# A change to a kernel

A Trainium2 kernel in Tile. Each change is traced through the code before it is run; then its result is given, and at the end why.

## The inputs

From the reference program:

~~~python
D_MODEL = 1024
BATCH = 1
SEQ = 1024
DEPTH = 2
DEC_BATCH = 1
DEC_SEQ = 1024
PAST_LEN = 128
N_EVEN = (DEPTH + 1) // 2
N_ODD = DEPTH // 2
EPS = 1e-5
D_SSD = D_MODEL
SSD_HEAD_DIM = 64
SSD_HEADS = D_SSD // SSD_HEAD_DIM
SSD_GROUPS = 2
SSD_STATE = 64
SSD_CHUNK = 128
D_CONV = 5
CONV_CH = D_SSD + 2 * SSD_GROUPS * SSD_STATE
D_ATT = D_MODEL
DA_HEAD_DIM = 64
DA_HEADS = D_ATT // (2 * DA_HEAD_DIM)
Q_BLOCK = 128
N_BUCKETS = 32
MAX_DISTANCE = 128
IN_AB = D_SSD + CONV_CH + 2 * SSD_HEADS + 4 * D_ATT
D_AB = D_SSD + D_ATT
D_S5 = D_MODEL
S5_GROUP = 16
S5_GROUPS = D_S5 // S5_GROUP
S5_STATE = 64
IN_C = 2 * D_S5
kernel_name = 'hybrid_ssd_diffattn_s5_encoder'
_first_inputs = setup_inputs
_narrow_inputs = setup_inputs
~~~

The reference program's inputs, by name, type and shape:

~~~text
x_prompt: float32 [1, 1024, 1024]
x_sample: float32 [1, 1024, 1024]
norm_w: float32 [2, 1024]
final_norm_w: float32 [1024]
rel_bias: float32 [32, 8]
w_in_ab: float32 [1, 1024, 6432]
conv_w: float32 [1, 5, 1280]
conv_b: float32 [1, 1280]
ssd_dt_bias: float32 [1, 2, 16]
ssd_A_log: float32 [1, 2, 16]
ssd_D: float32 [1, 16]
ssd_norm_w: float32 [1, 1024]
diff_lambda: float32 [1, 4, 64]
diff_subln_w: float32 [1, 128]
w_out_ab: float32 [1, 2048, 1024]
w_in_c: float32 [1, 1024, 2048]
s5_lambda_re: float32 [1, 2, 64, 64]
s5_lambda_im: float32 [1, 2, 64, 64]
s5_log_dt: float32 [1, 2, 64]
s5_B_re: float32 [1, 64, 64, 16]
s5_B_im: float32 [1, 64, 64, 16]
s5_C_re: float32 [1, 2, 64, 16, 64]
s5_C_im: float32 [1, 2, 64, 16, 64]
s5_D: float32 [1, 1024]
w_glu: float32 [1, 1024, 1024]
b_glu: float32 [1, 1024]
w_out_c: float32 [1, 1024, 1024]
~~~

## The kernel

This version passes the check below. Parts that the changes do not touch are left out, as marked.

~~~python
import math
from contextlib import ExitStack, contextmanager
import numpy as np
import concourse.bass as bass
import concourse.bacc as bacc
import concourse.tile as tile
from concourse import mybir
from concourse.bass_utils import run_bass_kernel_spmd
from concourse.masks import make_identity
F32 = mybir.dt.float32
F32R = mybir.dt.float32r
BF16 = mybir.dt.bfloat16
I32 = mybir.dt.int32
AF = mybir.ActivationFunctionType
AL = mybir.AluOpType
AX = mybir.AxisListType
PSUM = bass.MemoryType.PSUM
DRAM = bass.MemoryType.DRAM
S = 1024
D = 1024
NT = 8
H_SSD = 16
H_ATT = 8
EPS = 1e-5
VPRIO = 1000000
EVD, EVS = 5, 7
SLATE = 400
EB, ACOMB = 4, 2
HFAST = True
WB, WR = 18, 4
TOPL = 2048
Z0, X0, DT0, Q0, K0, V0, G0 = 0, 1024, 2304, 2336, 3360, 4384, 5408
BUCKET_EDGES = (8, 12, 16, 23, 32, 46, 64, 91)
def bucket_onehot():
    rel = np.arange(-1023, 1024)
    n = np.abs(rel)
    b = np.where(n < 8, n, 7 + sum((n >= e).astype(np.int64) for e in BUCKET_EDGES))
    b = b + np.where(rel > 0, 16, 0)
    oh = np.zeros((32, TOPL), np.float32)
    oh[b, np.arange(2047)] = 1.0
    return oh
class Kern:
    def __init__(self, ctx, tc, ins, outs):
        self.ctx, self.tc, self.nc = ctx, tc, tc.nc
        self.i = ins
        self.outs = outs
        self.n = 0
        self.queue = []
        self.dram = ctx.enter_context(tc.tile_pool(name="dram", bufs=1, space=DRAM))
        self.const = ctx.enter_context(tc.tile_pool(name="const", bufs=1))
        self.wp = ctx.enter_context(tc.tile_pool(name="wp", bufs=1))
        self.ap_ = ctx.enter_context(tc.tile_pool(name="actp", bufs=1))
        self.io = ctx.enter_context(tc.tile_pool(name="io", bufs=1))
        self.ps = ctx.enter_context(tc.tile_pool(name="ps", bufs=1, space=PSUM))
    def nm(self, p):
        self.n += 1
        return f"{p}_{self.n}"
    def dt_(self, shape, name, dt=F32):
        return self.dram.tile(shape, dt, tag=name, name=name)
    def ct(self, shape, name, dt=F32):
        return self.const.tile(shape, dt, tag=name, name=name)
    def psq(self):
        return self.ps.tile([128, 512], F32, tag="q", name=self.nm("q"), bufs=3)
    def psv(self):
        return self.ps.tile([128, 512], F32, tag="pv", name=self.nm("pv"), bufs=1)
    def pst(self):
        return self.ps.tile([128, 512], F32, tag="tr", name=self.nm("tr"), bufs=2)
    def psd(self):
        t = self.cur["ps"]
        return self.ps.tile([128, 512], F32, tag=t, name=self.nm(t), bufs=2)
    def hot(self):
        return self.tc.high_priority(offset=0)
    @contextmanager
    def stream(self, vec, pool=None, bufs=0):
        old = getattr(self, "cur", None)
        self.cur = dict(ps="tr" if vec else "dn", px="v" if vec else "p", ev=(pool, bufs))
        if vec:
            with self.tc.high_priority(offset=VPRIO):
                yield
        else:
            yield
        self.cur = old
    def dma(self, out, in_):
        self.nc.sync.dma_start(out=out, in_=in_)
    def mm(self, out, l, r, start, stop):
        self.nc.tensor.matmul(out, lhsT=l, rhs=r, start=start, stop=stop)
    def tt(self, out, a, b, op, eng=None):
        (eng or self.nc.vector).tensor_tensor(out=out, in0=a, in1=b, op=op)
    def stt(self, out, a, sc, b, op0, op1):
        self.nc.vector.scalar_tensor_tensor(out=out, in0=a, scalar=sc, in1=b, op0=op0, op1=op1)
    def ts(self, out, a, s1, op0, s2=None, op1=None):
        if op1 is None:
            self.nc.vector.tensor_scalar(out=out, in0=a, scalar1=s1, scalar2=None, op0=op0)
        else:
            self.nc.vector.tensor_scalar(out=out, in0=a, scalar1=s1, scalar2=s2, op0=op0, op1=op1)
    def act(self, out, in_, func=AF.Copy, **kw):
        self.nc.scalar.activation(out=out, in_=in_, func=func, **kw)
    def tp(self, out, in_, n=128):
        self.nc.tensor.transpose(out, in_, self.ident[:n, :n])
    C4 = dict(ab=2, E=3, G=2, x=2, y=4)
    def c4(self, sp, tag, shape=(128, 1024)):
        n = int(np.prod(shape[1:]))
        t = sp.tile([128, 1028 if tag == "ab" else 1024], F32, tag=tag, name=self.nm(tag), bufs=self.C4[tag])
        t = t[:shape[0], :n]
        if len(shape) == 3:
            t = t.rearrange("p (a b) -> p a b", b=shape[2])
        return t
    def rsqrt(self, pool, src, n, mul, add, extra=None, tag="rs", fast=False):
        nc = self.nc
        tag = self.cur["px"] + tag
        x = pool.tile([128, n], F32, tag=tag + "x", name=self.nm("rsx"), bufs=2)
        i_ = pool.tile([128, n], I32, tag=tag + "i", name=self.nm("rsi"), bufs=2)
        y = pool.tile([128, n], F32, tag=tag + "y", name=self.nm("rsy"), bufs=2)
        u = pool.tile([128, n], F32, tag=tag + "u", name=self.nm("rsu"), bufs=2)
# ... lines 115 to 129 left out
        for _ in range(3):
# ... lines 131 to 137 left out
    def setup(self):
# ... lines 139 to 141 left out
        def mask(name, cm, pat, base):
            t = self.ct([128, 128], name)
            nc.gpsimd.affine_select(out=t, in_=self.ones, pattern=[[pat, 128]], channel_multiplier=cm,
                                    base=base, compare_op=AL.is_ge, fill=0.0)
            return t
# ... lines 147 to 174 left out
        with self.tc.tile_pool(name="lam", bufs=1) as p:
            lq = p.tile([128, 4, 64], F32, tag="lq", name="lq")
            self.dma(lq, i["diff_lambda"].rearrange("o a b -> o (a b)").to_broadcast([128, 256]))
            pr = p.tile([128, 2, 64], F32, tag="pr", name="lpr")
            self.tt(pr, lq[:, 0::2, :], lq[:, 1::2, :], AL.mult)
            sm = p.tile([128, 2], F32, tag="sm", name="lsm")
# ... lines 181 to 185 left out
    def setup_bias(self, pool):
        nc = self.nc
        oh = pool.tile([32, TOPL], F32, tag="oh", name="oh")
        self.dma(oh, self.i["onehot"])
        rb = pool.tile([32, 8], F32, tag="rb", name="rb")
        self.dma(rb, self.i["rel_bias"])
        bh = pool.tile([8, TOPL], F32, tag="bh", name="bh")
# ... lines 193 to 203 left out
    def tick(self):
        if self.queue:
            self.queue.pop(0)()
    def load_w(self, w, c0, k0=0):
        hi, lo = [], []
        for k in range(8):
            raw = self.wp.tile([128, 512], F32, tag="raw", name=self.nm("raw"), bufs=WR)
            self.dma(raw, w[k0 + k * 128:k0 + k * 128 + 128, c0:c0 + 512])
            h = self.wp.tile([128, 512], F32R, tag="whl", name=self.nm("wh"), bufs=WB)
            l = self.wp.tile([128, 512], F32R, tag="whl", name=self.nm("wl"), bufs=WB)
            self.act(h, raw)
            self.tt(l, raw, h.bitcast(F32), AL.subtract, self.nc.gpsimd)
            hi.append(h)
            lo.append(l)
        return hi, lo
    def slots(self):
        return [[None, None], [None, None]]
    def slot(self):
        return tuple(self.ap_.tile([128, 4, 512], F32R, tag="act", name=self.nm("ac"), bufs=8)
                     for _ in range(2))
    def load_half(self, sl, th, hf):
        for kq in range(2):
            a = self.slot()
            for n, part in enumerate(a):
                self.dma(part.bitcast(F32), th[n, hf][4 * kq:4 * kq + 4].rearrange("k p t -> p k t"))
            sl[kq][hf] = a
    def load_slots(self, th):
        sl = self.slots()
        for hf in range(2):
            self.load_half(sl, th, hf)
        return sl
    def store_T(self, th, t, kq, hl):
        c = slice((t % 4) * 128, (t % 4) * 128 + 128)
        for n in range(2):
            self.dma(th[n, t // 4][4 * kq:4 * kq + 4, :, c].rearrange("k p t -> p k t"), hl[n].bitcast(F32))
    def store_split(self, src, th, t, kq, scale=1.0, wcol=None):
        hl = [self.ev(F32R).rearrange("p (k t) -> p k t", t=128) for _ in range(2)]
        self.tr_split2(src, hl[0], hl[1], slice(0, 128), scale, wcol)
        self.store_T(th, t, kq, hl)
    def mm_fm(self, out, sl, w, cb, hf):
        hi, lo = w
        c = slice(cb * 128, cb * 128 + 128)
        for k in range(8):
            ah, al = sl[k // 4][hf]
            wh, wl = hi[k][:, c], lo[k][:, c]
            self.mm(out, wh, ah[:, k % 4, :], k == 0, False)
            self.mm(out, wh, al[:, k % 4, :], False, False)
            self.mm(out, wl, ah[:, k % 4, :], False, k == 7)
    def mm_tm(self, out, sl, w, t):
        hi, lo = w
        c = slice((t % 4) * 128, (t % 4) * 128 + 128)
        for k in range(8):
            ah, al = sl[k // 4][t // 4]
            wh, wl = hi[k], lo[k]
            self.mm(out, ah[:, k % 4, c], wh, k == 0, False)
            self.mm(out, ah[:, k % 4, c], wl, False, False)
            self.mm(out, al[:, k % 4, c], wh, False, k == 7)
    def tr_split(self, src, kq, hi, lo, cols):
        p = self.pst().rearrange("p (k t) -> p k t", t=128)
        for k in range(4):
            self.tp(p[:, k, :], src[:, (kq * 4 + k) * 128:(kq * 4 + k) * 128 + 128])
        self.split(p, hi[:, :, cols], lo[:, :, cols])
    def split(self, p, hi, lo, scale=1.0):
        self.act(hi, p, AF.Copy, scale=scale)
        if scale == 1.0:
            self.tt(lo, p, hi.bitcast(F32), AL.subtract)
        else:
            self.stt(lo, p, scale, hi.bitcast(F32), AL.mult, AL.subtract)
    def sumsq(self, x, acc, j=None):
        if j is None:
            j = self.io.tile([128, x.free_size()], BF16, tag=self.cur["px"] + "junk", name=self.nm("junk"), bufs=1)
        self.act(j, x, AF.Square, accum_out=acc)
    def small(self, n, tag="sm"):
        return self.io.tile([128, n], F32, tag=self.cur["px"] + tag, name=self.nm(tag), bufs=4)
    def tr_split2(self, src, hi, lo, cols, scale=1.0, wcol=None):
        p = self.psd().rearrange("p (k t) -> p k t", t=128)
        for k in range(4):
            self.tp(p[:, k, :], src[:, k * 128:k * 128 + 128])
        if wcol is None:
            self.split(p, hi[:, :, cols], lo[:, :, cols], scale)
        else:
            for k in range(4):
                w = wcol[:, k:k + 1]
                self.act(hi[:, k, cols], p[:, k, :], AF.Copy, scale=w)
                self.stt(lo[:, k, cols], p[:, k, :], w, hi[:, k, cols].bitcast(F32), AL.mult, AL.subtract)
    def norm_first(self, sl, x, nw, p):
        wb = p.tile([128, 1024], F32, tag="wb", name="wb", bufs=1)
        self.dma(wb, nw.unsqueeze(0).to_broadcast([128, 1024]))
        jk = p.tile([128, 1024], BF16, tag="jk", name="jk", bufs=1)
        for hf in range(2):
            a = [self.slot(), self.slot()]
            sl[0][hf], sl[1][hf] = a
            xt = p.tile([128, 4, 1024], F32, tag="xt", name=self.nm("xt"), bufs=2)
            ss = p.tile([128, 4], F32, tag="ss", name=self.nm("ss"), bufs=2)
            for t in range(4):
                r0 = (hf * 4 + t) * 128
                self.dma(xt[:, t, :], x[r0:r0 + 128, :])
                self.sumsq(xt[:, t, :], ss[:, t:t + 1], jk)
            r = self.rsqrt(p, ss, 4, 1.0 / D, EPS, fast=True)
            for t in range(4):
                for kq in range(2):
                    c = slice(kq * 512, kq * 512 + 512)
                    self.stt(xt[:, t, c], xt[:, t, c], r[:, t:t + 1], wb[:, c], AL.mult, AL.mult)
                    q = self.psq().rearrange("p (k t) -> p k t", t=128)
                    for k in range(4):
                        self.tp(q[:, k, :], xt[:, t, kq * 512 + k * 128:kq * 512 + k * 128 + 128])
                    o = slice(t * 128, t * 128 + 128)
                    self.split(q, a[kq][0][:, :, o], a[kq][1][:, :, o])
    def norm_rows(self, sl, rows, nw, r):
        def one(t):
            hf, c = t // 4, slice((t % 4) * 128, (t % 4) * 128 + 128)
            if t % 4 == 0:
                sl[0][hf], sl[1][hf] = self.slot(), self.slot()
            x = [self.ev(), self.ev()]
            for kq in range(2):
                self.dma(x[kq], rows(t)[:, kq * 512:kq * 512 + 512])
            rt = r(t)
            for kq in range(2):
                self.ts(x[kq], x[kq], rt, AL.mult)
                self.tr_split2(x[kq], sl[kq][hf][0], sl[kq][hf][1], c, wcol=nw[:, 4 * kq:4 * kq + 4])
        def first(t):
            with self.tc.high_priority(offset=VPRIO):
                one(t)
        return [lambda t=t: first(t) for t in range(8)]
    def ev(self, dt=F32):
        pool, bufs = self.cur["ev"]
        return pool.tile([128, 512], dt, tag="ev", name=self.nm("ev"), bufs=bufs)
    def silu2(self, p, out):
        th = self.ev()
        self.act(th, p, AF.Tanh, scale=0.5)
        self.stt(out, th, 1.0, p, AL.add, AL.mult)
    def scratch(self, s):
        d = {}
        for h in range(8):
            d["qq", h] = self.dt_([2, 128, 1024], f"qq{s}_{h}")
            d["ql", h] = self.dt_([128, 1024], f"ql{s}_{h}")
            d["kk", h] = self.dt_([2, 128, 1024], f"kk{s}_{h}")
        for nb in range(2):
            for n in ("vh", "vl", "g", "z"):
                d[n, nb] = self.dt_([8, 128, 512], f"{n}{s}_{nb}")
        for b in range(11):
            d["xr", b] = self.dt_([128, 1024], f"xr{s}_{b}")
        for a in range(2):
            d["u", a] = self.dt_([1024, 512], f"u{s}_{a}")
            d["zc", a] = self.dt_([1024, 512], f"zc{s}_{a}")
        for nb in range(2):
            d["x2", nb] = self.dt_([8, 128, 512], f"x2{s}_{nb}")
        for b in range(8):
            d["xs", b] = self.dt_([8, 128, 128], f"xs{s}_{b}")
        for n in ("ys", "ya", "hg", "yc"):
            d[n] = {(p, hf): self.dt_([8, 128, 512], f"{n}{s}_{p}{hf}") for p in range(2) for hf in range(2)}
        d["acs"] = self.dt_([2, 8, 16, 128], f"acs{s}")
        for c in range(7):
            d["hb", c] = self.dt_([128, 512], f"hb{s}_{c}")
        for t in range(8):
            d["x1a", t] = self.dt_([128, 1024], f"x1a{s}_{t}")
        x1 = self.dt_([1024, 1024], f"x1{s}")
        d["x1"] = x1
        for t in range(8):
            d["x1", t] = x1[t * 128:t * 128 + 128, :]
        d["h"] = [self.dt_([1024, 512], f"h{s}_{q}") for q in range(2)]
        return d
# ... lines 366 to 382 left out
    def conv(self, s, d, sp, x):
        dtT = x["dtT"] = self.c4(sp, "y", (32, 1024))
        self.dma(dtT, d["xr", 10][0:32])
        for b in (8, 9, 0, 1, 2, 3, 4, 5, 6, 7):
# ... lines 387 to 398 left out
            else:
                n = "BT" if b == 8 else "CT"
                o = x[n] = sp.tile([128, 1024], F32, tag=n, name=self.nm(n), bufs=1)
                oT = x["B"] = sp.tile([128, 8, 128], F32, tag="Bt", name=self.nm("Bt"), bufs=1) if b == 8 else x["B"]
            self.stt(o, th, 1.0, a, AL.add, AL.mult)
            if b != 9:
                for q in range(2):
                    p = self.pst().rearrange("p (k t) -> p k t", t=128)
                    for k in range(4):
                        c = (q * 4 + k) * 128
                        self.tp(p[:, k, :], o[:, c:c + 128])
                    self.act(oT[:, q * 4:q * 4 + 4, :], p)
                if b < 8:
                    self.dma(d["xs", b].rearrange("c p e -> p c e"), oT)
            yield 7.0
    def proj_qk(self, s, sl, d):
        w = self.i["w_in_ab"][0]
        for which, c0 in (("q", Q0), ("k", K0)):
            for blk in range(2):
                ww = self.load_w(w, c0 + blk * 512)
                for cb in range(4):
                    h = blk * 4 + cb
                    for hf in range(2):
                        p = self.psd()
                        self.mm_fm(p, sl, ww, cb, hf)
                        hi, lo = self.ev(F32R), self.ev(F32R)
                        with self.hot():
                            self.split(p, hi, lo, -0.125 if which == "q" else 1.0)
                        c = slice(hf * 512, hf * 512 + 512)
                        hb, lb = hi.bitcast(F32), lo.bitcast(F32)
                        if which == "q":
                            for m in range(2):
                                for r in range(2):
                                    self.dma(d["qq", h][m, r * 64:r * 64 + 64, c], hb[m * 64:m * 64 + 64])
                            self.dma(d["ql", h][:, c], lb)
                        else:
                            self.dma(d["kk", h][0, 0:64, c], hb[0:64])
                            self.dma(d["kk", h][1, 64:128, c], hb[64:128])
                            self.dma(d["kk", h][0, 64:128, c], lb[0:64])
                            self.dma(d["kk", h][1, 0:64, c], lb[64:128])
                        yield 5.2
    def proj_tm(self, s, sl, d, which, c0, nxt=None):
        w = self.i["w_in_ab"][0]
        for nb in range(2):
            ww = self.load_w(w, c0 + nb * 512)
            for t in range(8):
                p = self.psd()
                self.mm_tm(p, sl, ww, t)
                if which == "v":
                    hi, lo = self.ev(F32R), self.ev(F32R)
                    with self.hot():
                        self.split(p, hi, lo)
                    self.dma(d["vh", nb][t], hi.bitcast(F32))
                    self.dma(d["vl", nb][t], lo.bitcast(F32))
                else:
                    o = self.ev()
                    with self.hot():
                        self.silu2(p, o)
                    if which == "g":
                        o4 = o.rearrange("p (h e) -> p h e", e=128)
                        self.tt(o4, o4, self.subw.unsqueeze(1).to_broadcast([128, 4, 128]), AL.mult,
                                self.nc.gpsimd)
                    self.dma(d[which, nb][t], o)
                if nxt and nb == 1 and t >= 4:
                    nxt.pop(0)()
    def ssd_dt(self, x, d, sp):
        nc = self.nc
        SH = (128, 2, 8, 16)
        def t(n, shape=SH):
            return sp.tile(list(shape), F32, tag="dt_" + n, name=self.nm(n), bufs=1)
# ... lines 469 to 475 left out
        for dr in range(2):
# ... lines 477 to 482 left out
        self.act(ef, ef, AF.Exp, scale=-1.0)
# ... lines 484 to 494 left out
        for dr in range(2):
            self.tt(a[:, dr], dt[:, dr],
                    self.An[:, dr * 16:dr * 16 + 16].unsqueeze(1).to_broadcast([128, 8, 16]), AL.mult)
        ea, w, cd, acs = xb, e, t("cd", (128, 2, 8, 8)), t("acs")
        def sums(lf, lb):
            p = self.pst()
            for dr, l in ((0, lf), (1, lb)):
                self.mm(p[:, dr * 128:dr * 128 + 128], l, a[:, dr].rearrange("p c h -> p (c h)"), True, True)
            return p[:, 0:256]
# ... lines 504 to 508 left out
        for dr in range(2):
            self.tp(p[:, dr * 128:dr * 128 + 128], acs[:, dr].rearrange("p c h -> p (c h)"))
        self.act(aT[:, 0:256], p[:, 0:256])
        for dr in range(2):
# ... lines 513 to 518 left out
        for dr in range(2):
# ... lines 520 to 523 left out
    def load_x(self, d, c, sp):
        xc = self.c4(sp, "x", (128, 16, 64))
        for b in range(8):
            self.dma(xc[:, 2 * b:2 * b + 2, :].rearrange("p h e -> p (h e)"), d["xs", b][c])
        return xc
    def ssd_state(self, x, xc, c, dr, sp):
        xw = self.c4(sp, "y", (128, 16, 64))
        self.tt(xw, xc, x["w"][:, dr, c].unsqueeze(2).to_broadcast([128, 16, 64]), AL.mult)
        p = self.pst()
        for g in range(2):
            self.mm(p[64 * g:64 * g + 64, :], x["B"][:, c, 64 * g:64 * g + 64],
                    xw[:, 8 * g:8 * g + 8, :], True, True)
        return p
    def ssd(self, s, x, d, sp):
# ... lines 538 to 540 left out
        for c in range(7, 0, -1):
# ... lines 542 to 544 left out
            Hn = sp.tile([128, 8, 64], F32, tag="Hf", name=self.nm("Hb"), bufs=2)
# ... lines 546 to 555 left out
        for c in range(8):
            xc = self.load_x(d, c, sp)
            ct = slice(c * 128, c * 128 + 128)
            M = []
            for g in range(2):
                hs = slice(8 * g, 8 * g + 8)
                gr = slice(64 * g, 64 * g + 64)
                AB = []
# ... lines 564 to 568 left out
                E = AB[1]
# ... lines 570 to 576 left out
                P = sp.tile([128, 2, 128], F32, tag="P", name=self.nm("P"), bufs=1)
                self.tt(P[:, 0, :], cb[:, 0:128], self.UI, AL.mult)
                self.tt(P[:, 1, :], cb[:, 0:128], self.LI, AL.mult)
                G = []
# ... lines 581 to 593 left out
            if c < 7:
                Hbc = sp.tile([128, 8, 64], F32, tag="Hbl", name=self.nm("Hbl"), bufs=1)
# ... lines 596 to 618 left out
            if c < 7:
                p = self.ssd_state(x, xc, c, 0, sp)
                pv = p.rearrange("p (h e) -> p h e", e=64)
                Hn = sp.tile([128, 8, 64], F32, tag="Hf", name=self.nm("Hf"), bufs=2)
# ... lines 623 to 636 left out
    def ssd_out(self, ys, c, yf, zt, sp):
# ... lines 638 to 641 left out
        for kq in range(2):
            hl = [sp.tile([128, 4, 128], F32R, tag="yhl", name=self.nm("yhl"), bufs=2) for _ in range(2)]
# ... lines 644 to 652 left out
    def head(self, s, h, d, hp):
        nc = self.nc
        nb, hc = h // 4, slice((h % 4) * 128, (h % 4) * 128 + 128)
        Kt = {}
        for m in (1, 0):
            Kt[m] = hp.tile([128, 1024], F32R, tag="K", name=self.nm("K"), bufs=3)
            self.dma(Kt[m].bitcast(F32), d["kk", h][m])
        tk = self.tsk[h]
        V = {}
        for n in ("vh", "vl"):
            for q in range(2):
                v = hp.tile([128, 4, 128], F32R, tag="V", name=self.nm("V"), bufs=4)
                self.dma(v.bitcast(F32), d[n, nb][q * 4:q * 4 + 4, :, hc].rearrange("k p e -> p k e"))
                V[n, q] = v
        s0 = hp.tile([128, 8], F32, tag="s0", name=self.nm("s0"), bufs=2)
        for half in range(2):
            oall = hp.tile([128, 4, 128], F32, tag="oall", name=self.nm("oall"), bufs=2)
            ssq = hp.tile([128, 4], F32, tag="ssq", name=self.nm("ssq"), bufs=2)
            gt = hp.tile([128, 4, 128], F32, tag="gt", name=self.nm("gt"), bufs=2)
            w0 = 512 if half == 0 else 0
            Tb = hp.tile([128, 1408], F32, tag=f"Tb{half}", name=self.nm("Tb"), bufs=1)
            self.dma(Tb, bass.AP(tensor=tk.tensor, offset=tk.offset + 127 + w0, ap=[[TOPL - 1, 128], [1, 1408]]))
            self.dma(gt, d["g", nb][half * 4:half * 4 + 4, :, hc].rearrange("k p e -> p k e"))
            for blk in range(2):
                b = half * 2 + blk
                qc = slice(b * 256, b * 256 + 256)
                Q = []
                for m in range(2):
                    q = hp.tile([128, 256], F32R, tag=f"Q{m}", name=self.nm("Q"), bufs=2)
                    self.dma(q.bitcast(F32), d["qq", h][m, :, qc])
                    Q.append(q)
                Ql = hp.tile([128, 256], F32R, tag="Ql", name=self.nm("Ql"), bufs=2)
                self.dma(Ql.bitcast(F32), d["ql", h][:, qc])
                wT = {}
                for q in range(2):
                    for n in ("h", "l"):
                        wT[n, q] = hp.tile([128, 4, 256], F32R, tag="wT", name=self.nm("wT"), bufs=4)
                for t2 in range(2):
                    t = b * 2 + t2
                    cq = slice(t2 * 128, t2 * 128 + 128)
                    E = []
                    st = hp.tile([128, 8], F32, tag="st", name=self.nm("st"), bufs=4)
                    for m in (1, 0):
                        mr = slice(64 * m, 64 * m + 64)
                        e = hp.tile([128, 1024], F32, tag="e", name=self.nm("e"), bufs=EB)
                        x0 = 896 - 128 * t - w0
                        for kh in range(2):
                            sp = self.psq()
                            kc = slice(kh * 512, kh * 512 + 512)
                            self.mm(sp, Q[m][:, cq], Kt[m][:, kc], True, False)
                            self.mm(sp, Ql[mr, cq], Kt[m][mr, kc], False, True)
                            nc.vector.tensor_tensor_reduce(
                                out=e[:, kc], in0=sp, in1=Tb[:, x0 + kh * 512:x0 + kh * 512 + 512], op0=AL.add,
                                op1=AL.min, scale=1.0, scalar=3.0e38 if kh == 0 else st[:, m:m + 1],
                                accum_out=st[:, m:m + 1] if kh == 0 else st[:, 2 + m:3 + m])
# ... lines 708 to 731 left out
                oT = hp.tile([128, 256], F32, tag="oT", name=self.nm("oT"), bufs=1)
# ... lines 733 to 743 left out
    def head_out(self, ya, h, half, oall, ssq, s0, gt, hp):
        s2 = hp.tile([128, 4], F32, tag="s2", name=self.nm("s2"), bufs=2)
# ... lines 746 to 751 left out
        py = self.psv()
# ... lines 753 to 758 left out
    def flush(self):
        if self.pending is not None:
            next(self.pending, None)
    def out0(self, s, d, part, x, sl1=None):
        sl = self.load_slots(d[("ys", "ya")[part]])
        if part == 1:
            ss = self.io.tile([128, 2, 8], F32, tag="oss", name=self.nm("oss"), bufs=2)
            r = [None, None]
            nxt = self.norm_rows(sl1, lambda t: d["x1", t], self.nw[:, 1, :],
                                 lambda t: r[t // 4][:, t % 4:t % 4 + 1])
        for nb in range(2):
            c = slice(nb * 512, nb * 512 + 512)
            ww = self.load_w(self.i["w_out_ab"][0], nb * 512, part * 1024)
            for t in range(8):
# ... lines 773 to 792 left out
    def s5_setup(self, p):
        nc, i = self.nc, self.i
        def t(n, shape, dt=F32, bufs=1):
            return p.tile(list(shape), dt, tag="m_" + n, name=self.nm(n), bufs=bufs)
        def by_pair(src_ps, dst):
            for gp in range(2):
                for dr in range(2):
                    nc.vector.tensor_copy(
                        out=dst[64 * gp:64 * gp + 64, dr, :].rearrange("p (a b) -> p a b", a=2),
                        in_=src_ps[:, dr * 64:dr * 64 + 64].rearrange("p (a g b) -> p a g b", a=2, g=2)[:, :, gp, :])
# ... lines 803 to 813 left out
        st = t("st", (128, 2, 32))
# ... lines 815 to 819 left out
        def v():
            k[0] += 1
            return t(f"v{k[0]}", (128, 2, 32))
# ... lines 823 to 826 left out
        MG = 12582912.0
# ... lines 828 to 838 left out
        def poly(out, co):
            self.ts(out, q2, co[0], AL.mult)
            for c in co[1:]:
                self.stt(out, out, c, q2, AL.add, AL.mult)
# ... lines 843 to 846 left out
        for _ in range(2):
# ... lines 848 to 852 left out
        pw = [t("pwr", (128, 2, 32, 9)), t("pwi", (128, 2, 32, 9))]
# ... lines 854 to 859 left out
        for e in range(2, 9):
# ... lines 861 to 865 left out
            self.tt(t2, bi, ar, AL.mult)
            self.tt(pw[1][:, :, :, e], t1, t2, AL.add)
        self.a8 = self.ct([128, 2, 2, 2, 2, 16], "a8")
        for dr in range(2):
            for a in range(2):
                pr = slice(16 * a, 16 * a + 16)
                for x in range(2):
                    nc.vector.tensor_copy(out=self.a8[:, a, dr, 0, x], in_=pw[0][:, dr, pr, 8])
                nc.vector.tensor_copy(out=self.a8[:, a, dr, 1, 0], in_=pw[1][:, dr, pr, 8])
                self.ts(self.a8[:, a, dr, 1, 1], pw[1][:, dr, pr, 8], -1.0, AL.mult)
# ... lines 876 to 913 left out
        tb = t("tb", (128, 32, 16))
        for dr in range(2):
# ... lines 916 to 940 left out
        NP = 4
        for q in range(32 // NP):
            pr = slice(q * NP, q * NP + NP)
            G, Hm = {}, {}
            for dr in range(2):
                def pwk(x, lo, n, rev):
                    ap = pw[x][:, dr, pr, lo:lo + n]
                    if rev:
                        ap = ap[:, :, ::-1]
                    return ap.unsqueeze(3).to_broadcast([128, NP, n, 16])
# ... lines 951 to 989 left out
            for qq in range(NP // 2):
# ... lines 991 to 1002 left out
                if qi % 8 == 0:
                    KA = t("KA", (128, 8, 240), bufs=2)
                KS = KA[:, qi % 8]
# ... lines 1006 to 1039 left out
    def s5_in(self, s, a, d, sp):
        u = sp.tile([128, 32, 8, 16], F32, tag="u", name=self.nm("u"), bufs=1)
# ... lines 1042 to 1045 left out
        U = u.rearrange("p g t c -> p g (t c)")
# ... lines 1047 to 1053 left out
    def s5_state(self, s, a, U, sp):
        nc = self.nc
        X = sp.tile([128, 2, 2, 16, 129], F32, tag="X", name=self.nm("X"), bufs=1)
        nc.gpsimd.memset(X[:, :, 0, :, 0:1], 0.0)
        nc.gpsimd.memset(X[:, :, 1, :, 128:129], 0.0)
        for gi in range(16):
            if gi % 2 == 0:
                m2 = sp.tile([128, 2, 4, 128], F32, tag="mio", name=self.nm("mi"), bufs=3)
                self.dma(m2, self.MIN[8 * a + gi // 2])
            mi = m2[:, gi % 2]
            p = self.psq().rearrange("p (x c) -> p x c", c=128)
            for gp in range(2):
                for x in range(4):
                    self.mm(p[64 * gp:64 * gp + 64, x, :], mi[:, x, 64 * gp:64 * gp + 64], U[:, 16 * gp + gi, :],
                            True, True)
            for dr in range(2):
                self.act(X[:, :, dr, gi, (1 - dr):(1 - dr) + 128], p[:, 2 * dr:2 * dr + 2, :])
            yield 1.0
        ta = [sp.tile([128, 2, 2, 16], F32, tag=f"ta{dr}", name=self.nm("ta"), bufs=1) for dr in range(2)]
        for c in range(1, 128):
            for dr in range(2):
                new = X[:, :, dr, :, c + 1] if dr == 0 else X[:, :, dr, :, 127 - c]
                old = X[:, :, dr, :, c] if dr == 0 else X[:, :, dr, :, 128 - c]
                tb = ta[dr]
                self.tt(tb, old.unsqueeze(1).to_broadcast([128, 2, 2, 16]), self.a8[:, a, dr], AL.mult)
                self.tt(new, new, tb[:, 0], AL.add)
                self.tt(new, new, tb[:, 1, ::-1, :], AL.add)
            if c % 4 == 3:
                yield 3.0
        return X
    def s5_out(self, s, a, U, X, d, sp):
        hrow = d["h"][a].rearrange("(c t) f -> c t f", t=8)
        for q in range(2):
            hb = {}
            for q4 in range(2):
                ps = [self.psq(), self.psq()]
                for k in range(4):
                    gi = q * 8 + q4 * 4 + k
                    if k % 2 == 0:
                        mo = sp.tile([128, 2, 4, 128], F32, tag="mio", name=self.nm("mo"), bufs=3)
                        self.dma(mo, self.MOUT[4 * a + gi // 4][:, gi % 4:gi % 4 + 2])
                        tm = sp.tile([128, 2, 2, 128], F32, tag="tm", name=self.nm("tm"), bufs=2)
                        self.dma(tm, self.T[a][gi:gi + 2].rearrange("g k b c -> k g b c"))
                    for gp in range(2):
# ... lines 1098 to 1100 left out
                        for dr in range(2):
                            for ri in range(2):
                                self.mm(o, X[rr, ri, dr, gi, dr:dr + 128], mo[rr, k % 2, 2 * dr + ri, :], False,
                                        dr == 1 and ri == 1)
                for gp in range(2):
                    p = ps[gp]
# ... lines 1107 to 1129 left out
    def glu(self, s, d, big=None):
        sl = self.load_slots(d["hg"])
        ex = big or self.cur["ev"][0]
        ld = lambda: (ex.tile([128, 512], F32, tag="ld", name=self.nm("ld"), bufs=6) if big else self.ev())
        sy = None
        if big:
            sy = [[tuple(big.tile([128, 4, 512], F32R, tag="yc", name=self.nm("yc"), bufs=8) for _ in range(2))
                   for _ in range(2)] for _ in range(2)]
        late = []
        def store(y, t, nb):
            if big:
                c = slice((t % 4) * 128, (t % 4) * 128 + 128)
                self.tr_split2(y, sy[nb][t // 4][0], sy[nb][t // 4][1], c, 0.125)
            else:
                self.store_split(y, d["yc"], t, nb, 0.125)
        for nb in range(2):
# ... lines 1146 to 1166 left out
    def out1(self, s, d, out, sl=None):
        sl = sl or self.load_slots(d["yc"])
        rows = d["x1"].rearrange("(c t) f -> t c f", t=8)
        orow = out.rearrange("(c t) f -> t c f", t=8)
        ss = self.io.tile([128, 8, 2], F32, tag="fss", name=self.nm("fss"), bufs=2)
        fw = []
        for nb in range(2):
# ... lines 1174 to 1199 left out
    def result(g):
        while True:
            try:
                next(g)
            except StopIteration as e:
                return e.value
    @staticmethod
    def drain(g):
        for _ in g:
            pass
    def run(self):
        tc = self.tc
        xs = [self.i["x_prompt"][0], self.i["x_sample"][0]]
        d = [self.scratch(0), self.scratch(1)]
        def work(name, side="left"):
            return tc.tile_pool(name=name, bufs=1, side=side, reuse_waits="tile")
        def D0(s, sl, nxt=None):
            self.proj_fm(s, sl, d[s])
            for which, c0 in (("z", Z0), ("qk", 0), ("v", V0), ("g", G0)):
                if which == "qk":
                    self.drain(self.proj_qk(s, sl, d[s]))
                else:
                    self.proj_tm(s, sl, d[s], which, c0, nxt if which == "g" else None)
            self.queue += nxt or []
        @contextmanager
        def P(bufs, pool):
            with self.stream(False, pool, bufs):
                yield
        def V(name, f, bufs=0):
            with self.stream(True), work(name) as sp:
                self.cur["ev"] = (sp, bufs)
                f(sp)
        def ST(sp):
            self.setup_bias(sp)
        def MS(sp):
            self.drain(self.s5_setup(sp))
        def SS(s):
            def f(sp):
                x = {}
                self.drain(self.conv(s, d[s], sp, x))
                self.ssd_dt(x, d[s], sp)
                self.drain(self.ssd(s, x, d[s], sp))
            return f
        def HH(s):
            def f(sp):
                self.pending = None
                for h in range(8):
                    self.drain(self.head(s, h, d[s], sp))
                self.flush()
                self.flush()
            return f
        def S5(s):
            def f(sp):
                for a in range(2):
                    g = self.s5_in(s, a, d[s], sp)
                    U = self.result(g)
                    X = self.result(self.s5_state(s, a, U, sp))
                    self.drain(self.s5_out(s, a, U, X, d[s], sp))
            return f
        rx = self.ct([128, 8], "rx")
        def NR(sp):
            ss = sp.tile([128, 8], F32, tag="ss", name="ss1", bufs=1)
            for t in range(8):
                xt = sp.tile([128, 1024], F32, tag="x", name=self.nm("xt"), bufs=3)
                jk = sp.tile([128, 1024], BF16, tag="jk", name=self.nm("jk"), bufs=1)
                self.dma(xt, xs[1][t * 128:t * 128 + 128, :])
                self.sumsq(xt, ss[:, t:t + 1], jk)
            self.nc.vector.tensor_copy(out=rx, in_=self.rsqrt(sp, ss, 8, 1.0 / D, EPS, fast=True))
        def NF(sp):
            self.norm_first(sl0, xs[0], self.i["norm_w"][0], sp)
# ... lines 1270 to 1273 left out
        with tc.high_priority(offset=-SLATE):
            self.setup()
        V("nr", NR)
        with work("evd", "right") as ep:
            with P(EVD, ep):
                D0(0, sl0, self.norm_rows(sl1, lambda t: xs[1][t * 128:t * 128 + 128, :], self.nw[:, 0, :],
                                           lambda t: rx[:, t:t + 1]))
            V("bias", ST)
            V("msetup", MS)
            V("ssd0", SS(0))
# ... lines 1284 to 1304 left out
def build(nc, names_shapes, out_shapes):
    ins = {n: nc.dram_tensor(f"in_{n}_dram", sh, F32, kind="ExternalInput").ap() for n, sh in names_shapes}
    outs = [nc.dram_tensor(f"out_{i}_dram", sh, F32, kind="ExternalOutput").ap()
            for i, sh in enumerate(out_shapes)]
    with tile.TileContext(nc, schedule_with_timeline_sim=True) as tc:
        with ExitStack() as ctx:
            k = Kern(ctx, tc, ins, [o[0] for o in outs])
            k.run()
    return k
def kernel(**inputs):
    nc = bacc.Bacc("TRN2", target_bir_lowering=False, num_devices=1)
    arrays = {n: np.ascontiguousarray(a) for n, a in inputs.items()}
    arrays["onehot"] = bucket_onehot()
    build(nc, [(n, a.shape) for n, a in arrays.items()], [(1, S, D), (1, S, D)])
    nc.finalize()
    r = run_bass_kernel_spmd(nc, [{f"in_{n}_dram": a for n, a in arrays.items()}], core_ids=[0])
    return r.results[0]["out_0_dram"], r.results[0]["out_1_dram"]
~~~

## The check

Each version is built for the chip and then run in the instruction-level simulator with its race detector on. The run must end, and the outputs must be finite and agree with the reference within bounds. A version can fail by a data race, a semaphore race, a deadlock, NaN or inf, wrong values, a read of memory that it has not written, or a refusal by the build. The simulator fills memory that was never written with NaN and refuses most reads of bytes that still belong to an earlier tile. Tile gives a tile its slot at its first write; tiles of one tag take their slots in the order in which the code first writes them, while other ready work may be reordered; a deadlock over slots is found when the kernel is built.

## Change 1, to the kernel above

~~~diff
--- before.py
+++ after.py
@@ -238,7 +238,7 @@
             self.dma(th[n, t // 4][4 * kq:4 * kq + 4, :, c].rearrange("k p t -> p k t"), hl[n].bitcast(F32))
     def store_split(self, src, th, t, kq, scale=1.0, wcol=None):
         hl = [self.ev(F32R).rearrange("p (k t) -> p k t", t=128) for _ in range(2)]
-        self.tr_split2(src, hl[0], hl[1], slice(0, 128), scale, wcol)
+        self.tr_split2(src, hl[0], hl[1], slice(0, 128), scale, wcol, self.psv)
         self.store_T(th, t, kq, hl)
     def mm_fm(self, out, sl, w, cb, hf):
         hi, lo = w
@@ -275,17 +275,17 @@
         self.act(j, x, AF.Square, accum_out=acc)
     def small(self, n, tag="sm"):
         return self.io.tile([128, n], F32, tag=self.cur["px"] + tag, name=self.nm(tag), bufs=4)
-    def tr_split2(self, src, hi, lo, cols, scale=1.0, wcol=None):
-        p = self.psd().rearrange("p (k t) -> p k t", t=128)
+    def tr_split2(self, src, hi, lo, cols, scale=1.0, wcol=None, ps=None):
+        p = (ps or self.psd)().rearrange("p (k t) -> p k t", t=128)
         for k in range(4):
             self.tp(p[:, k, :], src[:, k * 128:k * 128 + 128])
         if wcol is None:
             self.split(p, hi[:, :, cols], lo[:, :, cols], scale)
         else:
-            for k in range(4):
-                w = wcol[:, k:k + 1]
-                self.act(hi[:, k, cols], p[:, k, :], AF.Copy, scale=w)
-                self.stt(lo[:, k, cols], p[:, k, :], w, hi[:, k, cols].bitcast(F32), AL.mult, AL.subtract)
+            q = src.rearrange("p (k t) -> p k t", t=128)
+            self.tt(q, p, wcol.unsqueeze(2).to_broadcast([128, 4, 128]), AL.mult)
+            self.act(hi[:, :, cols], q)
+            self.tt(lo[:, :, cols], q, hi[:, :, cols].bitcast(F32), AL.subtract, self.nc.gpsimd)
     def norm_first(self, sl, x, nw, p):
         wb = p.tile([128, 1024], F32, tag="wb", name="wb", bufs=1)
         self.dma(wb, nw.unsqueeze(0).to_broadcast([128, 1024]))
@@ -309,20 +309,25 @@
                         self.tp(q[:, k, :], xt[:, t, kq * 512 + k * 128:kq * 512 + k * 128 + 128])
                     o = slice(t * 128, t * 128 + 128)
                     self.split(q, a[kq][0][:, :, o], a[kq][1][:, :, o])
-    def norm_rows(self, sl, rows, nw, r):
+    def norm_rows(self, sl, rows, nw, r, ps=None):
+        x = {}
+        def load(t):
+            x[t] = [self.ev(), self.ev()]
+            for kq in range(2):
+                self.dma(x[t][kq], rows(t)[:, kq * 512:kq * 512 + 512])
         def one(t):
             hf, c = t // 4, slice((t % 4) * 128, (t % 4) * 128 + 128)
             if t % 4 == 0:
                 sl[0][hf], sl[1][hf] = self.slot(), self.slot()
-            x = [self.ev(), self.ev()]
             for kq in range(2):
-                self.dma(x[kq], rows(t)[:, kq * 512:kq * 512 + 512])
-            rt = r(t)
-            for kq in range(2):
-                self.ts(x[kq], x[kq], rt, AL.mult)
-                self.tr_split2(x[kq], sl[kq][hf][0], sl[kq][hf][1], c, wcol=nw[:, 4 * kq:4 * kq + 4])
+                self.ts(x[t][kq], x[t][kq], r(t), AL.mult)
+                self.tr_split2(x[t][kq], sl[kq][hf][0], sl[kq][hf][1], c, wcol=nw[:, 4 * kq:4 * kq + 4], ps=ps)
         def first(t):
             with self.tc.high_priority(offset=VPRIO):
+                if t == 0:
+                    load(t)
+                if t < 7:
+                    load(t + 1)
                 one(t)
         return [lambda t=t: first(t) for t in range(8)]
     def ev(self, dt=F32):
@@ -335,9 +340,8 @@
     def scratch(self, s):
         d = {}
         for h in range(8):
-            d["qq", h] = self.dt_([2, 128, 1024], f"qq{s}_{h}")
-            d["ql", h] = self.dt_([128, 1024], f"ql{s}_{h}")
-            d["kk", h] = self.dt_([2, 128, 1024], f"kk{s}_{h}")
+            for n in "qk":
+                d[n, h] = self.dt_([2, 128, 1024], f"{n}{s}_{h}")
         for nb in range(2):
             for n in ("vh", "vl", "g", "z"):
                 d[n, nb] = self.dt_([8, 128, 512], f"{n}{s}_{nb}")
@@ -348,8 +352,7 @@
             d["zc", a] = self.dt_([1024, 512], f"zc{s}_{a}")
         for nb in range(2):
             d["x2", nb] = self.dt_([8, 128, 512], f"x2{s}_{nb}")
-        for b in range(8):
-            d["xs", b] = self.dt_([8, 128, 128], f"xs{s}_{b}")
+        d["xs"] = self.dt_([8, 128, 8, 128], f"xs{s}")
         for n in ("ys", "ya", "hg", "yc"):
             d[n] = {(p, hf): self.dt_([8, 128, 512], f"{n}{s}_{p}{hf}") for p in range(2) for hf in range(2)}
         d["acs"] = self.dt_([2, 8, 16, 128], f"acs{s}")
@@ -409,7 +412,7 @@
                         self.tp(p[:, k, :], o[:, c:c + 128])
                     self.act(oT[:, q * 4:q * 4 + 4, :], p)
                 if b < 8:
-                    self.dma(d["xs", b].rearrange("c p e -> p c e"), oT)
+                    self.dma(d["xs"][:, :, b, :].rearrange("c p e -> p c e"), oT)
             yield 7.0
     def proj_qk(self, s, sl, d):
         w = self.i["w_in_ab"][0]
@@ -425,17 +428,8 @@
                         with self.hot():
                             self.split(p, hi, lo, -0.125 if which == "q" else 1.0)
                         c = slice(hf * 512, hf * 512 + 512)
-                        hb, lb = hi.bitcast(F32), lo.bitcast(F32)
-                        if which == "q":
-                            for m in range(2):
-                                for r in range(2):
-                                    self.dma(d["qq", h][m, r * 64:r * 64 + 64, c], hb[m * 64:m * 64 + 64])
-                            self.dma(d["ql", h][:, c], lb)
-                        else:
-                            self.dma(d["kk", h][0, 0:64, c], hb[0:64])
-                            self.dma(d["kk", h][1, 64:128, c], hb[64:128])
-                            self.dma(d["kk", h][0, 64:128, c], lb[0:64])
-                            self.dma(d["kk", h][1, 0:64, c], lb[64:128])
+                        self.dma(d[which, h][0, :, c], hi.bitcast(F32))
+                        self.dma(d[which, h][1, :, c], lo.bitcast(F32))
                         yield 5.2
     def proj_tm(self, s, sl, d, which, c0, nxt=None):
         w = self.i["w_in_ab"][0]
@@ -523,8 +517,7 @@
         x.update(dt=dt, acs=acs, ea=ea, w=w, cd=cd)
     def load_x(self, d, c, sp):
         xc = self.c4(sp, "x", (128, 16, 64))
-        for b in range(8):
-            self.dma(xc[:, 2 * b:2 * b + 2, :].rearrange("p h e -> p (h e)"), d["xs", b][c])
+        self.dma(xc.rearrange("p h e -> p (h e)"), d["xs"][c].rearrange("p b e -> p (b e)"))
         return xc
     def ssd_state(self, x, xc, c, dr, sp):
         xw = self.c4(sp, "y", (128, 16, 64))
@@ -656,7 +649,10 @@
         Kt = {}
         for m in (1, 0):
             Kt[m] = hp.tile([128, 1024], F32R, tag="K", name=self.nm("K"), bufs=3)
-            self.dma(Kt[m].bitcast(F32), d["kk", h][m])
+            k = d["k", h]
+            o, st = (0, 131072) if m == 0 else (131072 + 65536, -131072)
+            self.dma(Kt[m].bitcast(F32), bass.AP(tensor=k.tensor, offset=k.offset + o,
+                                                 ap=[[st, 2], [1024, 64], [1, 1024]]))
         tk = self.tsk[h]
         V = {}
         for n in ("vh", "vl"):
@@ -679,10 +675,12 @@
                 Q = []
                 for m in range(2):
                     q = hp.tile([128, 256], F32R, tag=f"Q{m}", name=self.nm("Q"), bufs=2)
-                    self.dma(q.bitcast(F32), d["qq", h][m, :, qc])
+                    dq = d["q", h]
+                    self.dma(q.bitcast(F32), bass.AP(tensor=dq.tensor, offset=dq.offset + m * 65536 + b * 256,
+                                                     ap=[[0, 2], [1024, 64], [1, 256]]))
                     Q.append(q)
                 Ql = hp.tile([128, 256], F32R, tag="Ql", name=self.nm("Ql"), bufs=2)
-                self.dma(Ql.bitcast(F32), d["ql", h][:, qc])
+                self.dma(Ql.bitcast(F32), d["q", h][1, :, qc])
                 wT = {}
                 for q in range(2):
                     for n in ("h", "l"):
@@ -765,7 +763,7 @@
             ss = self.io.tile([128, 2, 8], F32, tag="oss", name=self.nm("oss"), bufs=2)
             r = [None, None]
             nxt = self.norm_rows(sl1, lambda t: d["x1", t], self.nw[:, 1, :],
-                                 lambda t: r[t // 4][:, t % 4:t % 4 + 1])
+                                 lambda t: r[t // 4][:, t % 4:t % 4 + 1], self.psv if s == 1 else None)
         for nb in range(2):
             c = slice(nb * 512, nb * 512 + 512)
             ww = self.load_w(self.i["w_out_ab"][0], nb * 512, part * 1024)
@@ -1139,7 +1137,7 @@
         def store(y, t, nb):
             if big:
                 c = slice((t % 4) * 128, (t % 4) * 128 + 128)
-                self.tr_split2(y, sy[nb][t // 4][0], sy[nb][t // 4][1], c, 0.125)
+                self.tr_split2(y, sy[nb][t // 4][0], sy[nb][t // 4][1], c, 0.125, ps=self.psv)
             else:
                 self.store_split(y, d["yc"], t, nb, 0.125)
         for nb in range(2):
@@ -1279,8 +1277,8 @@
                 D0(0, sl0, self.norm_rows(sl1, lambda t: xs[1][t * 128:t * 128 + 128, :], self.nw[:, 0, :],
                                            lambda t: rx[:, t:t + 1]))
             V("bias", ST)
+            V("ssd0", SS(0))
             V("msetup", MS)
-            V("ssd0", SS(0))
             V("head0", HH(0))
             with P(EVD, ep):
                 D0(1, sl1)
~~~

### Trace

1. The hunks, in order.
- `store_split`, `glu.store`: transposes go to `self.psv` (tag "pv", 1 bank).
- `tr_split2`: new `ps` argument; the `wcol` path writes the product back into `src` on VectorE, ScalarE makes `hi`, GpSimd makes `lo`.
- `norm_rows`: `load(t+1)` is issued before `one(t)`; tag "ev" holds more tiles.
- `scratch`: "qq", "ql", "kk" become `d["q",h]`, `d["k",h]` [2,128,1024]; `d["xs"]` becomes one [8,128,8,128] tensor.
- `conv`, `load_x`: new views of `d["xs"]`.
- `proj_qk`: stores hi to index 0, lo to index 1.
- `head`: hand-built DRAM patterns for `Kt`, `Q`; `Ql` from index 1.
- `out0`: passes `self.psv` when `s == 1`.
- `run`: "ssd0" is traced before "msetup".

2. K pattern. One index of `d["k",h]` is 131072 elements, 64 rows are 65536. For m=0: offset 0, step 131072: partitions 0-63 get hi rows 0-63, partitions 64-127 get lo rows 0-63. The old `kk[0]` held `hb[0:64]`, `lb[0:64]`. For m=1: offset 196608 is lo rows 64-127, then 65536 is hi rows 64-127; the old `kk[1]` held `lb[64:128]`, then `hb[64:128]`. The last element is 196608+63·1024+1023 = 262143, inside the tensor. `Kt[1][64:128]` is hi, which `Ql[mr]` needs. Whether a negative outer DRAM step is accepted, the Trainium skill does not say; this stays a small build risk.

3. Q pattern. Offset `m*65536 + b*256`, `[0,2]` repeats hi rows 64m..64m+63 twice, as the old `r` loop did. For m=1, b=3: the last element is 65536+768+64512+255 = 131071, still inside hi. The Trainium skill, page "DMA: Bandwidth & Descriptors", allows a repeating source; it warns that a leading dimension of 2 limits the engines, which costs speed only. Both patterns name `k.tensor` and `dq.tensor`, written by `proj_qk` for hf 0 and 1, so the columns read are all written.

4. `d["xs"]`. `conv` writes `[:, :, b, :]` for b=0..7 as "p c e". `load_x` reads `[c]` as "p (b e)", 1024 contiguous elements, block b at columns 128b, equal to heads 2b, 2b+1. `self.drain(self.conv(...))` finishes all eight writes in trace order before `ssd` reads.

5. New `wcol` path. `tt(q, p, wcol...)` runs on VectorE with one PSUM tensor input and one SBUF input, which is legal. Does overwriting `src` hurt? The four transposes read `src` and write `p`, and the product reads `p`, so it follows them. `norm_rows` never reads `x[t][kq]` afterwards. The GpSimd subtract has only SBUF operands, in the form `load_w` uses for an F32R output. Values: hi+lo = p·w, as before. Other `wcol` callers, if any, would sit in lines left out.

6. PSUM. Tags stay q 3, pv 1, tr 2, dn 2: 8 banks. Each "pv" tile in `tr_split2` is written, read and finished inside the call. A cycle with `head_out`'s `py = self.psv()` would need `py` held across a yield; those lines are left out.

7. Tag "ev" in D0(0), pool `ep`, `EVD` = 5 slots. In "g", nb=1, each t allocates `o`, then `th` in `silu2`; `th` is written first.
- t=4: th, o are written, o is stored. `first(0)` loads x0 (2) and x1 (2), and `one(0)` frees x0. x1 stays live.
- t=5: x1 (2) + th + o = 4. `first(1)` loads x2: x1+x2 = 4.
- t=7: `first(3)` loads x4, which stays live until `first(4)`.
By count, the peak is 4 of 5. That holds only if `one(t)` can run when traced.

8. Can it? `one(0)` runs `self.slot(), self.slot()`: 4 "act" tiles. The tag has 8 slots, and `sl0` holds all 8 (2 kq × 2 hf × hi/lo). The hf=0 tiles are last read by `mm_tm` at nb=1, t=3, so `one(0..3)` depend only on earlier work. At t=3 the evacuation needs th and o, written before x0 in code order. No cycle.

9. `first(4..7)`. `self.queue += nxt` defers them to `tick()`. `one(4)` needs the hf=1 slots, last read by `mm_tm` at t=7. That matmul needs a "dn" bank; t=7's th and o are written before x4, so they never wait on it. The new fact is that x4's two slots stay held from the end of D0(0) until the first `tick()`. The callers of `tick` are left out. The next user of `ep` is `D0(1, sl1)`, whose `proj_fm` reads `sl1`; `sl1[.][1]` is `None` until `first(4)` is traced, so the ticks come early in it. Up to then 3 slots remain. If a tick falls while one other ev tile is live, x4+x5+1 = 5 still fits; two other live tiles across a tick would not, and nothing printed shows that.

10. Stream at the deferred ticks. `self.ev()` uses `self.cur["ev"]` at call time. x4 comes from `ep`, which is open across `with P(EVD, ep): D0(1, sl1)`. The vector streams in between use their own pools, so they take no slot from x4.

11. `out0`, part 1. `rows(t)` is `d["x1", t]`. `first(t)` now reads `d["x1", t+1]` one call earlier. Who writes it before that read? The writes and the pops are in lines 773 to 792, left out. The printed lines give a bound: `r` has two entries, one per four rows, and `r(t)` needs the sums of squares of all rows in its half, complete only after nb=1. So `first(0)` is traced after rows 0-3 are final, and `first(0..2)` read rows 1-3 safely. `first(3)` reads row 4. If pops start at t=4 as in `proj_tm`, `first(3)` comes at t=7, after row 4's store. If `first(0..3)` all popped at t=3, row 4 would be unwritten; the printed lines do not show that. `first(4..6)` need `r[1]`, hence all rows written, and `t < 7` keeps the index at 7.

12. Order in `run`. `SS(0)` uses `d[0]` and constants of `setup`. `s5_setup` makes `a8`, `MIN`, `MOUT`, `T`, read by the S5 stages, which still follow. `a8` is a const tile, now created later; its size is unchanged. No printed SSD line reads an S5 name.

13. Weighing. The address changes reproduce the old layouts exactly, and the printed slot counts fit. No fault is certain. Possible ones, in order: a refusal of the negative step, a slot deadlock on "ev" or "pv" found at build, an early read of `d["x1", 4]`. The riskiest new access is `load(t + 1)` in `out0`; it is bounded by `r[t // 4]`, which forces each half to be written first, except for row 4, which depends on the pop position. The forecast is a pass.

Verdict before the run: it passes the check (chance of passing: 66 in 100).

### Result

The version was refused by the build.

~~~text
ValueError: I-7342: neuron-cc cannot compile the DMA traced at kernel.py:84. Its source access pattern on k0_0_73 is [[-131072, 2], [1024, 64], [1, 1024]] ([step, count] in elements, after Bass reshaped it to match the other side), starting at element 196608. Dim 0 has a step of -131072, and only a later dim may step backwards through DRAM. Issue one DMA for each step of dim 0, or copy in forward order and reorder afterwards (a matmul with a flipped identity reverses the partitions of finite values).
  line 1317, in kernel: nc.finalize()
~~~

## Trying a fix

Step 2 left this open as a build risk. The refused source is `Kt[1]`'s in `head`: start 196608 is `131072 + 65536`, and `st = -131072` is dim 0's step. Only m=1 steps backwards there, so only that load needs one DMA per index.

~~~diff
--- before.py
+++ after.py
@@ -651,7 +651,11 @@
             Kt[m] = hp.tile([128, 1024], F32R, tag="K", name=self.nm("K"), bufs=3)
             k = d["k", h]
-            o, st = (0, 131072) if m == 0 else (131072 + 65536, -131072)
-            self.dma(Kt[m].bitcast(F32), bass.AP(tensor=k.tensor, offset=k.offset + o,
-                                                 ap=[[st, 2], [1024, 64], [1, 1024]]))
+            if m == 0:
+                self.dma(Kt[m].bitcast(F32), bass.AP(tensor=k.tensor, offset=k.offset,
+                                                     ap=[[131072, 2], [1024, 64], [1, 1024]]))
+            else:
+                kb = Kt[m].bitcast(F32)
+                for n in range(2):
+                    self.dma(kb[64 * n:64 * n + 64], k[1 - n, 64:128])
         tk = self.tsk[h]
         V = {}
~~~

Both m=1 sources now run forwards: lo rows 64-127 fill partitions 0-63 and hi rows 64-127 fill 64-127, as before. The refusal came at `nc.finalize()`, after the tile context had closed, so slots were already assigned without a deadlock. Two writes to one K tile add no tile. A fault from the early read of `d["x1", 4]` remains possible, since its pops are left out; a pass is likelier. Chance of passing: 82 in 100.

The patched version passed the check.

The run confirms that the refusal is gone and the values agree; the patched version was not run on a chip. It cures the fault: each m=1 half is read forwards. "needs one DMA per index" is too strong: `proj_qk` could store K rows 64-127 with the indices swapped, at the cost of more stores. The patch gives up the single load of `Kt[1]`. The other hunks were not tested alone.

## Why change 1 failed

The deciding rule comes from the message: in a DMA's DRAM pattern only a later dim may step backwards, never dim 0. Being in bounds does not exempt a pattern from it. The kernel before the change needed no such step, because `proj_qk` stored `kk[1]` already swapped and `head` read `d["kk", h][m]` as a plain slice.

On a chip. The build refuses this version, so no program exists and nothing reaches a chip.

The trace in hindsight. Step 2 worked out the addresses correctly and then wrote "this stays a small build risk". The word "small" had no support: correct addresses say nothing of whether the build accepts the step. Step 13 ranked this refusal first, yet forecast a pass and named `load(t + 1)` as the riskiest new access.

The printed code showed the contrast. The other hand-built DMA patterns in `head` have dim 0 steps of `TOPL - 1`, 0 and, for `Kt[0]`, 131072, and the printed reversals (`ap[:, :, ::-1]`, `tb[:, 1, ::-1, :]`) are later dims of SBUF tiles, not of DRAM patterns. A backward dim 0 on a DMA had no printed precedent and is traced on every build, whereas the "ev", "pv" and `d["x1", 4]` suspicions hung on unseen lines. The patched version leaves the lines behind those suspicions as the change made them, and it passed.

To carry over. When a change alters the DRAM access pattern of a DMA, hand-built or sliced, check the sign of the step on dim 0, once the pattern is reshaped to match the other side, for every branch of the loop: the build accepts a backward step only on a later dim.
